# A change to a kernel

A Trainium2 kernel in raw Bass. Each change is traced through the code before it is run; then its result is given, and at the end why.

## The inputs

From the reference program:

~~~python
D_MODEL = 1024
BATCH = 1
SEQ = 256
DEPTH = 2
DEC_BATCH = 8
DEC_SEQ = 1
PAST_LEN = 1024
PAGE_SIZE = 128
N_A_LAYERS = DEPTH // 2
N_B_LAYERS = DEPTH - N_A_LAYERS
CHUNK = 128
GATE_WIDTH = 2 * D_MODEL
N_GATE_GROUPS = 8
GROUP_WIDTH = GATE_WIDTH // N_GATE_GROUPS
HEAD_DIM = 128
N_HEADS = D_MODEL // HEAD_DIM
ROT_DIM = HEAD_DIM // 4
ROPE_THETA = 500000.0
MOBA_BLOCK = 256
MOBA_TOPK = 3
Q_BLOCK = 64
N_EXPERT_GROUPS = 4
EXPERTS_PER_GROUP = 4
N_EXPERTS = N_EXPERT_GROUPS * EXPERTS_PER_GROUP
EXPERT_TOPK = 2
EXPERT_FF = D_MODEL // 2
EPS = 1e-6
kernel_name = 'hybrid_gmlp_moba_hmoe_step'
~~~

The reference program's inputs, by name, type and shape:

~~~text
x_prompt: float32 [1, 256, 1024]
x_sample: float32 [8, 1, 1024]
cache_k: float32 [80, 128, 8, 128]
cache_v: float32 [80, 128, 8, 128]
page_table: int32 [8, 8]
a_norm_g: float32 [1, 1024]
a_w_in: float32 [1, 1024, 4096]
a_ln_g: float32 [1, 2048]
a_ln_b: float32 [1, 2048]
a_w_s: float32 [1, 8, 128, 128]
a_b_s: float32 [1, 8, 128]
a_w_out: float32 [1, 2048, 1024]
kv_norm_g: float32 [1024]
w_kv: float32 [1024, 2048]
k_norm_g: float32 [128]
b_norm_g: float32 [1, 1024]
b_w_q: float32 [1, 1024, 1024]
q_norm_g: float32 [1, 128]
b_w_o: float32 [1, 1024, 1024]
moe_norm_g: float32 [2, 1024]
moe_w_rg: float32 [2, 1024, 4]
moe_b_rg: float32 [2, 4]
moe_w_re: float32 [2, 1024, 16]
moe_b_re: float32 [2, 16]
moe_w_gate: float32 [2, 16, 1024, 512]
moe_w_up: float32 [2, 16, 1024, 512]
moe_w_down: float32 [2, 16, 512, 1024]
~~~

## The kernel

This version passes the check below. Parts that the changes do not touch are left out, as marked.

~~~python
from contextlib import ExitStack
import concourse.bass as bass
from concourse import mybir
F32, I32 = mybir.dt.float32, mybir.dt.int32
ACT, ALU, AX = mybir.ActivationFunctionType, mybir.AluOpType, mybir.AxisListType
P = 128
D = 1024
KT = D // P
NP_TOK, NS = 256, 8
T = NP_TOK + NS
TILES = [(0, P), (P, P), (2 * P, NS)]
GW = 2 * D
# ... lines 13 to 20 left out
NE, NPAIR, EF = 16, 8, 512
FT = EF // P
NGRP, EPG = 4, 4
NPAGE, PAGE, NBLK = 8, 128, 4
CAP = 64
# ... lines 26 to 55 left out
    half = ROT // 2
# ... lines 57 to 96 left out
def program(nc, a, o):
    ctx = ExitStack()
    with ctx:
# ... lines 100 to 110 left out
        ident, ones, earlier = const("ident"), const("ones"), const("earlier")
# ... lines 112 to 157 left out
        hot = region(14700, 2, 3, 2 * CAP)
# ... lines 159 to 165 left out
        hg = region(12600, 2, KT, P)
        sg = region(9352, EF)
        he = region(9864, EF)
        heT = region(10376, FT, P)
# ... lines 170 to 187 left out
        heD = region(2376, FT, T)
# ... lines 189 to 218 left out
        PB = [ctx.enter_context(nc.psum_tensor(f"bank{i}", [P, 512], F32)) for i in range(8)]
# ... lines 220 to 229 left out
        def v_bank(j):
            return PB[V_BANKS[j]] if j < V_FIRST else PB[j % 2]
        def u_bank(j):
            return PB[j % 4]
        def y_bank(i, j):
            last_pair = isinstance(i, int) and i == NPAIR - 1
# ... lines 236 to 247 stand in the diff
            for s in range(first, first + slots):
                filled[s] += each * times
        def expert_stages(l):
            for name, first in (("gate", GATE0), ("up", UP0), ("down", DOWN0)):
                stage(f"{name}0_{l}", first[l])
            stage(f"gate_odd{l}", GATE_ODD[l], times=NPAIR // 2)
            stage(f"gate_even{l}", GATE_EVEN[l], times=NPAIR // 2 - 1)
# ... lines 255 to 261 stand in the diff
        expert_stages(0)
        def stage_at(name, slots, each=16):
            before[name] = list(filled)
            for s in slots:
                filled[s] += each
        for name in ("w_0", "w_1", "K0", "K1", "V0", "K2", "V1", "K3", "w_2", "V2", "K4", "V3", "K5", "V4", "K6", "V5",
                     "K7", "V6", "V7"):
            n = int(name[1:].replace("_", ""))
            if name[0] == "w":
                stage_at(name, W_QKV[n])
            else:
                stage_at(name, (K_SLOT if name[0] == "K" else V_SLOT)[n], each=64)
        stage_at("w_o", W_O)
        expert_stages(1)
        full = [sem(f"full{s}") for s in range(8)]
        def arrived(eng, name, slot, nth=1, each=16):
            eng.wait_ge(full[slot], before[name][slot] + each * nth)
# ... lines 279 to 281 left out
        xn_made, xn_turned, v_first = sem("xn_made"), sem("xn_turned"), sem("v_first")
# ... lines 283 to 299 left out
        lgT_made, lg_out, hr_out, hr_kept = (sem(n) for n in ["lgT_made", "lg_out", "hr_out", "hr_kept"])
        h_stored = sem("h_stored")
        half_read, HALVES_FROM = v_turned, CT // 4
        cleared = ws_masked
        soft_in, soft_out, chose_made, rank_out, many_set, moe_done = (sem(n) for n in [
            "soft_in", "soft_out", "chose_made", "rank_out", "many_set", "moe_done"])
        hx_made, HX = x_kept, KT
# ... lines 307 to 312 stand in the diff
        gr_load = [[sem(f"gr_load{l}{b}") for b in range(2)] for l in L2]
        silu_made, he_made, heT_out, heT_made = (pair_of(n) for n in ["silu_made", "he_made", "heT_out", "heT_made"])
        dr_lo, dr_hi, sT_made, y_out, y_added = (pair_of(n) for n in [
            "dr_lo", "dr_hi", "sT_made", "y_out", "y_added"])
        sD_made, hD_made, yD_out, yD_added = silu_made, he_made, y_out, y_added
        gcol_out, gcol_made, gD_out, gb_made = dr_lo, sT_made, heT_out, heT_made
        vecD = dr_hi
# ... lines 320 to 336 left out
        def slot(s, k):
            return W[:, s, :].rearrange("p (k n) -> p k n", k=k)
        @block.sync
        def _(sp):
            for t in range(2):
                sp.dma_start(xr[:, t, :], a["x_prompt"][0, t * P:(t + 1) * P, :]).then_inc(x_load[t], 16)
            sp.dma_start(xr[0:NS, 2, :], a["x_sample"].rearrange("b s d -> (b s) d")).then_inc(x_load[2], 16)
            w_in = w_rows(a["a_w_in"][0], KT)
            sp.dma_start(slot(0, 2)[:, 0, :], w_in[:, 0, GW:2 * GW]).then_inc(v_first, 16)
            sp.dma_start(slot(0, 2)[:, 1, :], w_in[:, 1, GW:2 * GW]).then_inc(full[0], 16)
            for q in range(1, 4):
                sp.dma_start(slot(q, 2), w_in[:, 2 * q:2 * q + 2, GW:2 * GW]).then_inc(full[q], 16)
            for q in range(4):
                sp.dma_start(slot(4 + q, 2), w_in[:, 2 * q:2 * q + 2, 0:GW]).then_inc(full[4 + q], 16)
            w_out = a["a_w_out"][0].rearrange("(c p) n -> p c n", p=P)
            sp.wait_ge(v_out, CT)
            for q in range(4):
                sp.wait_ge(ln_load, 32 * (q + 1))
                sp.dma_start(slot(q, 4), w_out[:, 4 * q:4 * q + 4, :]).then_inc(full[q], 16)
            def experts(layer):
                gate = a["moe_w_gate"][layer].rearrange("e (p k) n -> e p k n", k=KT)
                up = a["moe_w_up"][layer].rearrange("e (p k) n -> e p k n", k=KT)
                down = a["moe_w_down"][layer].rearrange("e (f p) n -> e p f n", p=P)
                def load(i, first, weights, k):
                    for e in range(2):
                        sp.dma_start(slot(first + e, k), weights[bass.ds(2 * i + e, 1)].rearrange("e p k n -> (e p) k n"))\
                            .then_inc(full[first + e], 16)
                load(0, GATE0[layer], gate, KT)
                if layer == 1:
                    sp.wait_ge(s_made, 4 * NS)
                load(0, UP0[layer], up, KT)
                if layer == 0:
                    sp.wait_ge(a_out, KT)
                else:
                    sp.wait_ge(pv_out, NS)
                load(0, DOWN0[layer], down, FT)
                if layer == 1:
                    sp.wait_ge(wo_out, KT)
                load(1, GATE_ODD[layer], gate, KT)
                def load_part(i, first, weights, k, part):
                    for e in range(2):
                        src = weights[2 * i + e:2 * i + e + 1].rearrange("e p k n -> (e p) k n")
                        sp.dma_start(slot(first + e, k)[:, part * k // 2:(part + 1) * k // 2, :],
                                     src[:, part * k // 2:(part + 1) * k // 2, :]).then_inc(full[first + e], 16)
                sp.wait_ge(half_read, HALVES_FROM + 2 * layer + 1)
                load_part(1, UP[layer], up, KT, 0)
                sp.wait_ge(gate_out[layer], 1)
                load_part(1, UP[layer], up, KT, 1)
                sp.wait_ge(half_read, HALVES_FROM + 2 * layer + 2)
                load_part(1, DOWN[layer], down, FT, 0)
                sp.wait_ge(up_out[layer], 1)
                load_part(1, DOWN[layer], down, FT, 1)
                sp.wait_ge(down_out[layer], 1)
                def load_pair(i, gate_slot):
                    sp.wait_ge(gate_out[layer], i - 1)
                    load(i, gate_slot, gate, KT)
                    sp.wait_ge(up_out[layer], i)
# ... lines 394 to 402 stand in the diff
                return ap.rearrange("(k p) n -> p k n", k=KT)
            w_kv = w_blocks(a["w_kv"])
            w_of = [w_blocks(a["b_w_q"][0]), w_kv[:, :, 0:D], w_kv[:, :, D:2 * D]]
            def load_half(m, half):
                s = W_QKV[m][half]
                sp.dma_start(slot(s, KT), w_of[m][:, :, 512 * half:512 * (half + 1)]).then_inc(full[s], 16)
            def load_pages(pool, slots, s, part):
                for g in range(4 * part, 4 * part + 4):
                    page = sp.value_load(pages[0:1, s * NPAGE + g:s * NPAGE + g + 1],
                                         min_val=0, max_val=pool.shape[0] - 1)
                    sp.dma_start(W[:, slots[s][part], (g % 4) * D:(g % 4 + 1) * D],
                                 pool[bass.ds(page, 1)].rearrange("a p h d -> (a p) (h d)"))\
                        .then_inc(full[slots[s][part]], 16)
            def load_k(s, part):
                load_pages(a["cache_k"], K_SLOT, s, part)
            def load_v(s, part):
                load_pages(a["cache_v"], V_SLOT, s, part)
            def load_w_o(part):
# ... lines 421 to 430 stand in the diff
                    (s_made, 6, load_v, 1, 0), (pv_out, 1, load_v, 1, 1),
                    (pv_out, 1, load_k, 3, 0), (unit_out, 6, load_k, 3, 1),
                    (s_made, 8, load_half, 2, 0), (s_made, 10, load_half, 2, 1),
                    (pv_out, 2, load_v, 2, 0), (pv_out, 2, load_v, 2, 1),
                    (unit_out, 8, load_k, 4, 0), (s_made, 12, load_k, 4, 1),
                    (s_made, 14, load_v, 3, 0), (pv_out, 3, load_v, 3, 1),
                    (pv_out, 3, load_k, 5, 0), (s_made, 16, load_k, 5, 1),
                    (unit_out, 10, load_v, 4, 0), (s_made, 18, load_v, 4, 1),
                    (pv_out, 4, load_k, 6, 0), (pv_out, 4, load_k, 6, 1),
                    (unit_out, 12, load_v, 5, 0), (s_made, 20, load_v, 5, 1),
                    (s_made, 22, load_k, 7, 0), (pv_out, 5, load_k, 7, 1),
# ... lines 442 to 444 left out
                sp.wait_ge(ready, n)
                if load in (load_half, load_k, load_v):
                    load(which, part)
                elif load is load_w_o:
                    load(part)
            sp.wait_ge(pv_out, NS - 1)
            experts(1)
            for t, (t0, n) in enumerate(TILES):
                sp.wait_ge(yr_made, t + 1)
                sp.wait_ge(yr_late, t + 1)
                dst = o["y_prompt"][0, t0:t0 + n, :] if t < 2 else o["y_sample"].rearrange("b s d -> (b s) d")
                sp.dma_start(dst, yr[0:n, t, :]).then_inc(y_stored, 16)
            sp.wait_ge(y_stored, 16 * 3)
            sp.wait_ge(stored, 16 * 4)
            sp.wait_ge(k_stored, 16 * 5)
        @block.gpsimd
        def _(pool):
            arrived(pool, "v", 0)
# ... lines 463 to 499 left out
            def moe(l):
# ... lines 501 to 516 left out
                with pool.If(flag <= LIMIT):
                    for i in range(2, NPAIR):
# ... lines 519 to 540 left out
        def _(act):
# ... lines 542 to 592 left out
            def moe(l, then):
# ... lines 594 to 607 left out
                def copy_hg(i, b):
                    act.wait_ge(turned[l], 2 * i - 1)
                    nc.scalar.activation(hg[:, b, 0:KT // 2, :], PB[0][:, :].rearrange("p (k s) -> p k s", s=P),
                                         ACT.Copy).then_inc(hg_lo[l], 1)
                load_table(ACT.Silu)
                act.wait_ge(first_out, FIRST_OUT + 2 * l + 1)
                nc.scalar.activation(gr[:, 0, 0:512], PB[0][:, :], ACT.Copy).then_inc(rows_lo, 1)
                act.wait_ge(first_turned, FIRST_OUT + 2 * l + 1)
                nc.scalar.activation(hg[:, 0, 0:KT // 2, :], PB[0][:, :].rearrange("p (k s) -> p k s", s=P), ACT.Copy)\
                    .then_inc(first_lo, 1)
# ... lines 618 to 638 stand in the diff
                    def all_tokens(i):
                        for c in range(2 * FT):
                            act.wait_ge(gD_out[l], i * (2 * FT) + c + 1)
                            wait_for(act, hD_made[l], i * (2 * FT) + c)
                            nc.scalar.activation(sgD, PB[c % 2][:, 0:T], ACT.Silu).then_inc(sD_made[l], 1)
                    all_tokens(0)
                    with act.Fori(1, NPAIR) as i:
# ... lines 646 to 715 left out
            for s in range(1, NS + 1):
# ... lines 717 to 732 left out
                elif s == 3:
                    keep_values(8)
                elif s == 4:
# ... lines 736 to 771 left out
        def _(pe):
            mm, tr = nc.tensor.matmul, nc.tensor.transpose
# ... lines 774 to 814 left out
            def turn_mixing():
# ... lines 816 to 823 left out
                mm(PB[2][0:NS, 0:NG], ones[0:1, 0:NS], wsr[0:1, :, 0], start=True, stop=True).then_inc(ws_turned, 1)
            def turn_v(j):
# ... lines 826 to 833 left out
                for t, (t0, n) in enumerate(TILES):
                    last = tr(PB[4 + t][0:n, (j % 4) * P:(j % 4 + 1) * P], vT[:, j, t0:t0 + n], ident)
                if j % 4 == 3:
                    last.then_inc(v_turned, 1)
            def mix(g):
# ... lines 839 to 843 left out
                for i in range(2):
                    for t, (t0, n) in enumerate(TILES):
                        to = PB[4 + g % 2][:, (2 * i + t) * P:(2 * i + t + 1) * P] if t < 2 else \
                            PB[6 + g % 2][:, i * NS:(i + 1) * NS]
                        last = mm(to, vr[0:n, t, (2 * g + i) * P:(2 * g + i + 1) * P],
                                  wsT[:, g, :] if t < 2 else d8[0:NS, g, :], start=True, stop=True)
                last.then_inc(mix_out, 1)
            def w_in_product(base, j, k, bank):
                return mm(bank[:, 0:T], slot(base + k // 2, 2)[:, k % 2, j * P:(j + 1) * P], hT[:, k, :],
                          start=(k == 0), stop=(k == KT - 1))
            for k in range(KT):
                h_ready(k)
                if k == 0:
                    pe.wait_ge(v_first, 16)
                elif k == 1 or k % 2 == 0:
                    arrived(pe, "v", k // 2)
# ... lines 860 to 875 left out
            for j in range(CT):
                if j >= 4:
                    pe.wait_ge(u_gelu, j - 3)
                elif j >= 2:
# ... lines 880 to 882 left out
                for k in range(KT):
                    if j == 0 and k % 2 == 0:
                        arrived(pe, "u", 4 + k // 2)
# ... lines 886 to 892 left out
            for j in range(KT):
# ... lines 894 to 897 left out
                for c in range(CT):
                    if j == 0 and c % 2 == 0:
                        pe.wait_ge(um_made, c + 2)
                    if j == 0:
                        if c % 4 == 0:
                            arrived(pe, "wout", c // 4)
                    last = mm(PB[j % 2][:, 0:T], slot(c // 4, 4)[:, c % 4, j * P:(j + 1) * P], vT[:, c, :],
# ... lines 905 to 913 left out
            def keep_clock(n):
                for _ in range(n):
                    mm(PB[1][:, 0:P], ident, ident, start=True, stop=True)
            def turn_y(k):
                pe.wait_ge(moe_done, KT + k + 1)
                for t, (t0, n) in enumerate(TILES):
                    last = tr(PB[3 * (k // 4) + t][0:n, (k % 4) * P:(k % 4 + 1) * P], xT[:, k, t0:t0 + n], ident)
                if k % 4 == 3:
                    last.then_inc(y_turned, 1)
            def moe(l):
                def weights_of(i, odd, nth):
# ... lines 925 to 931 stand in the diff
                              ident[0:32 + NGRP + NE, 0:32 + NGRP + NE])
                last.then_inc(lg_out, 1)
                keep_clock(8)
                pe.wait_ge(chose_made, l + 1)
                ranks = PB[2][:, 256:256 + 3 * NE]
                mm(ranks, earlier, chose.rearrange("p t e -> p (t e)"), start=True, stop=False)
                mm(ranks[:, NE:3 * NE].rearrange("p (t e) -> p t e", t=2), ones,
                   bc(chose[:, 0:1, :], [P, 2, NE]), start=False, stop=False)
                mm(ranks[:, 2 * NE:3 * NE], ones, chose[:, 1, :], start=False, stop=True).then_inc(rank_out, 1)
                keep_clock(3)
                def first_rows():
                    pe.wait_ge(hr_kept, 6 * l + 6)
                    pe.wait_ge(hot_made[l], 1)
                    for half in range(2):
                        for t, (t0, n) in enumerate(TILES):
                            last = mm(PB[half][:, :], hot[0:n, 0, t, :], hr[0:n, t, 512 * half:512 * (half + 1)],
                                      start=(t == 0), stop=(t == 2))
                        last.then_inc(first_out, 1)
                    for half, kept in ((0, rows_lo), (1, rows_hi)):
                        pe.wait_ge(kept, FIRST_HG + l + 1)
                        for k in range(KT // 2):
                            last = tr(PB[half][:, k * P:(k + 1) * P], gr[:, 0, (4 * half + k) * P:(4 * half + k + 1) * P], ident)
                        last.then_inc(first_turned, 1)
                def owners(i, b):
                    pe.wait_ge(hot_made[l], max(i, 1) + 1 if isinstance(i, int) else i + 1)
                    if not (isinstance(i, int) and i == 1):
                        pe.wait_ge(owner_made[l], max(i, 1) if isinstance(i, int) else i)
                    for t in range(3):
                        last = mm(PB[7][:, 0:3], hot[:, b, t, :], marks[:, b, t, :], start=(t == 0), stop=(t == 2))
                    last.then_inc(owner_out[l], 1)
                def turn_rows(n, b):
                    pe.wait_ge(gr_load[l][b], 16 * (n + 1))
                    for half in range(2):
                        for k in range(KT // 2):
                            last = tr(PB[half][:, k * P:(k + 1) * P],
                                      gr[:, b, (4 * half + k) * P:(4 * half + k + 1) * P], ident)
                        last.then_inc(turned[l], 1)
# ... lines 969 to 972 left out
                with pe.If(flag <= LIMIT):
                    def scatter(i, blocks=range(KT)):
                        if blocks[0] == 0:
                            pe.wait_ge(dr_lo[l], i + 1)
                            pe.wait_ge(dr_hi[l], i + 1)
                            pe.wait_ge(sT_made[l], i + 1)
                        for j in blocks:
                            if isinstance(i, int) and i == NPAIR - 1:
                                if j >= 2:
                                    pe.wait_ge(moe_done, l * KT + j - 1)
                            elif j >= 4:
                                pe.wait_ge(y_added[l], i * KT + j - 3)
                            last = mm(y_bank(i, j)[:, 0:T], dr[:, j, :], sT, start=True, stop=True)
                            last.then_inc(y_out[l], 1)
                            if l == 0 and isinstance(i, int) and i == NPAIR - 1 and j >= 2:
                                sum_square(1, sqB, j - 2)
                            if l == 1 and isinstance(i, int) and i == NPAIR - 1 and j >= 2:
                                turn_y(j - 2)
                    def pair(i, odd, nth):
                        first, last_pair = (isinstance(i, int) and i == n for n in (0, NPAIR - 1))
                        if first:
                            pe.wait_ge(first_lo, FIRST_HG + l + 1)
                        else:
                            pe.wait_ge(hg_lo[l], i)
                            pe.wait_ge(hg_hi[l], i)
                        gate, up, down = weights_of(i, odd, nth)
                        for (base, name, fill), bank, out in ((gate, PB[2], gate_out), (up, PB[3], up_out)):
                            for e in range(2):
                                arrived(pe, name, base + e, fill)
                            if not first:
                                pe.wait_ge(he_made[l], i)
                            for k in range(KT):
                                if first and k == KT // 2:
                                    pe.wait_ge(first_hi, FIRST_HG + l + 1)
                                for e in range(2):
                                    last = mm(bank[64 * e:64 * e + 64, :], hg[:, int(odd), k, CAP * e:CAP * (e + 1)],
                                              slot(base + e, KT)[:, k, :], start=(k == 0), stop=(k == KT - 1))
# ... lines 1010 to 1012 left out
                            if not first:
                                scatter(i - 1, range(0, KT // 2) if out is gate_out else range(KT // 2, KT))
                        if first:
                            owners(0, 0)
                        pe.wait_ge(he_made[l], i + 1)
                        if not first:
                            pe.wait_ge(y_added[l], i * KT - 3)
                        for f in range(FT):
                            last = tr(PB[6][:, f * P:(f + 1) * P], he[:, f * P:(f + 1) * P], ident)
                        last.then_inc(heT_out[l], 1)
                        if not first:
                            pe.wait_ge(y_added[l], i * KT)
                        if first:
                            turn_rows(0, 1)
                        if not (isinstance(i, int) and i >= NPAIR - 2):
                            owners(i + 2, int(odd))
                        if not (first or last_pair):
                            turn_rows(nth - int(odd), 1 - int(odd))
                        for e in range(2):
                            arrived(pe, down[1], down[0] + e, down[2])
                        pe.wait_ge(heT_made[l], i + 1)
                        if not first:
                            pe.wait_ge(dr_lo[l], i)
                            pe.wait_ge(dr_hi[l], i)
                        for f in range(FT):
                            for half in range(2):
                                for e in range(2):
                                    last = mm(PB[4 + half][64 * e:64 * e + 64, :], heT[:, f, CAP * e:CAP * (e + 1)],
# ... lines 1041 to 1053 stand in the diff
                        sum_square(1, sqB, KT - 1)
                    else:
                        turn_y(KT - 2)
                        turn_y(KT - 1)
                with pe.Else():
                    pe.wait_ge(h_stored, 48 * (l + 1))
                    pe.wait_ge(gr_load[l][1], 16)
                    pe.wait_ge(first_lo, FIRST_HG + l + 1)
                    pe.wait_ge(first_hi, FIRST_HG + l + 1)
                    for k in range(KT):
                        if k >= 2:
                            pe.wait_ge(hg_hi[l], k - 1)
                        for t, (t0, n) in enumerate(TILES):
                            last = tr(PB[k % 2][:, t0:t0 + n], hr[0:n, t, k * P:(k + 1) * P], ident[0:n, 0:n])
                        last.then_inc(turned[l], 1)
                    pe.wait_ge(hg_hi[l], KT)
                    def all_tokens(i, odd, nth):
                        for e in range(2):
                            pe.wait_ge(gb_made[l], i * 2 + e + 1)
                            for t, (t0, n) in enumerate(TILES):
                                last = mm(PB[7][:, t0:t0 + n], gb[0:n, t, :], ident[0:n, 0:n], start=True, stop=True)
                            last.then_inc(gcol_out[l], 1)
# ... lines 1076 to 1081 stand in the diff
                                for base, bank in ((gate[0], PB[f % 2]), (up[0], PB[2 + f % 2])):
                                    for k in range(KT):
                                        last = mm(bank[:, 0:T], slot(base + e, KT)[:, k, f * P:(f + 1) * P], hT[:, k, :],
                                                  start=(k == 0), stop=(k == KT - 1))
                                    if e == 1 and f == FT - 1 and base == gate[0]:
                                        last.then_inc(gate_out[l], 1)
                                last.then_inc(gD_out[l], 1)
                            pe.wait_ge(hD_made[l], i * (2 * FT) + (e + 1) * FT)
                            for j in range(KT):
                                c = e * KT + j
                                wait_for(pe, yD_added[l], i * (2 * KT) + (c - 1 if c >= 2 else 0))
                                for f in range(FT):
                                    last = mm(PB[4 + j % 2][:, 0:T], slot(down[0] + e, FT)[:, f, j * P:(j + 1) * P], heD[:, f, :],
                                              start=(f == 0), stop=(f == FT - 1))
                                last.then_inc(yD_out[l], 1)
                        pe.wait_ge(yD_out[l], i * (2 * KT) + 2 * KT)
                        if isinstance(i, int) and i == 0:
                            pe.sem_inc(half_read, 2)
                        pe.sem_inc(up_out[l], 1)
                        pe.sem_inc(down_out[l], 1)
                    all_tokens(0, False, None)
                    with pe.Fori(0, NPAIR // 2 - 1) as j:
                        all_tokens(2 * j + 1, True, j + 1)
                        all_tokens(2 * j + 2, False, j + 1)
                    all_tokens(NPAIR - 1, True, NPAIR // 2)
# ... lines 1107 to 1114 left out
            def sample_part(m, h, h_base, banks):
                for half in range(2):
                    arrived(pe, f"w_{m}", W_QKV[m][half])
                    for k in range(KT):
# ... lines 1119 to 1121 left out
                        last = mm(banks[half][32 * c:32 * c + 32, :], h[:, k, T - 32:T], slot(W_QKV[m][half], KT)[:, k, :],
                                  start=(k < 4), stop=(k >= 4), tile_position=(0, 32 * c))
                last.then_inc(part_out, 1)
            def sample_sum(m, banks):
                pe.wait_ge(part_kept, 2 * m + 2)
                for half in range(2):
                    last = mm(banks[half][0:NS, :], const("sum4"), parts[m][:, half, :], start=True, stop=True)
                last.then_inc(sum_out, 1)
            def project(u, ks):
                m, half, t = unit(u)
                if ks[0] == 0:
                    if 10 > u >= 2 and u != 9:
                        pe.wait_ge(unit_normed, u - 1)
                    elif u == 9:
                        pe.wait_ge(vs_kept, 2)
                    elif u >= 10:
                        pe.wait_ge(vr_kept, u - 9)
                    arrived(pe, f"w_{m}", W_QKV[m][half])
                h = hk if m else hq
                for k in ks:
                    last = mm(PB[u % 2][:, :], h[:, k, t * P:(t + 1) * P], slot(W_QKV[m][half], KT)[:, k, :],
# ... lines 1143 to 1146 left out
            def turn(u):
# ... lines 1148 to 1150 left out
                for h in range(4):
                    last = tr(PB[2][:, h * P:(h + 1) * P], rw[:, u % 2, h * HD:(h + 1) * HD], ident)
                last.then_inc(turn_out, 1)
            def queries(s, half):
                mm(PB[6 + half][:, :], bc(ident[0:NS, s:s + 1], [NS, P]), q_s[0:NS, 512 * half:512 * (half + 1)],
# ... lines 1156 to 1167 left out
            mm(PB[5][:, 0:H * NS], ones[0:NS, :], ownx[0:NS, :, :].rearrange("p h s -> p (h s)"), start=True, stop=True)\
# ... lines 1169 to 1175 left out
            def prompt_logits(h):
# ... lines 1177 to 1181 left out
                mm(PB[0][:, 0:P], kq[:, H + h, 0:P], kq[:, h, 0:P], start=True, stop=True)
                mm(PB[0][:, P:3 * P], kq[:, H + h, P:2 * P], kq[:, h, 0:2 * P], start=True, stop=True).then_inc(ps_out, 1)
# ... lines 1184 to 1204 left out
            for s in range(1, NS + 1):
# ... lines 1206 to 1213 left out
                tr(PB[5][0:H, 128:256], pmx, ident).then_inc(pm_turned, 1)
# ... lines 1215 to 1222 left out
                mm(PB[3][:, 256:264], ones[0:H, :], dg[0:H, :], start=True, stop=True).then_inc(mb_out, 1)
# ... lines 1224 to 1234 left out
                mm(PB[5][:, 264:272], ones, rsum, start=True, stop=True).then_inc(den_out, 1)
# ... lines 1236 to 1291 left out
        def _(dve):
# ... lines 1293 to 1353 left out
            def norm_v(b):
                dve.wait_ge(ln_load, 32 * (b + 1))
                for t, (_, n) in enumerate(TILES):
                    part = vr[0:n, t, 512 * b:512 * (b + 1)]
                    ran(v.tensor_scalar(part, part, mv[0:n, t, 0:1], vrstd[0:n, t:t + 1], ALU.subtract, ALU.mult))
                settle()
                for i, op in ((0, ALU.mult), (1, ALU.add)):
                    for t, (_, n) in enumerate(TILES):
                        part = vr[0:n, t, 512 * b:512 * (b + 1)]
# ... lines 1363 to 1387 left out
            def moe(l, then):
# ... lines 1389 to 1430 left out
                def slots_of(i, b):
                    v.tensor_tensor(hot[:, b, :, :].rearrange("p t (e s) -> p t e s", e=2),
                                    bc(const("iota").unsqueeze(1).unsqueeze(1), [P, 3, 2, CAP]),
                                    bc(rank[:, :, bass.ds(2 * i, 2)].unsqueeze(3), [P, 3, 2, CAP]), ALU.is_equal)\
# ... lines 1435 to 1446 left out
                def onehot(i, b):
                    dve.wait_ge(owner_out[l], max(i - 1, 2) if isinstance(i, int) else i - 1)
                    v.tensor_copy(marks[:, b, :, 0:2], gates[:, :, bass.ds(2 * i, 2)])
                    slots_of(i, b)
                def owner_rows(i, b, n):
                    dve.wait_ge(owner_out[l], i + 1 if not (isinstance(i, int) and i == 1) else 1)
                    if not (isinstance(i, int) and i <= 2):
# ... lines 1454 to 1456 left out
                def copy_hg(i, b):
                    dve.wait_ge(turned[l], 2 * i)
                    v.tensor_copy(hg[:, b, KT // 2:KT, :], PB[1][:, :].rearrange("p (k s) -> p k s", s=P))\
                        .then_inc(hg_hi[l], 1)
# ... lines 1461 to 1463 left out
                v.tensor_copy(hg[:, 0, KT // 2:KT, :], PB[1][:, :].rearrange("p (k s) -> p k s", s=P)).then_inc(first_hi, 1)
                owner_rows(1, 1, 0)
                dve.wait_ge(many_set, l + 1)
                flag = dve.value_load(many[P - 1:P, 0:1], min_val=0, max_val=T)
                with dve.If(flag <= LIMIT):
                    def add_y(i, blocks=range(KT)):
                        for j in blocks:
                            dve.wait_ge(y_out[l], i * KT + j + 1)
                            v.tensor_tensor(xT[:, j, :], xT[:, j, :], y_bank(i, j)[:, 0:T], ALU.add).then_inc(
# ... lines 1473 to 1485 stand in the diff
                            dve.wait_ge(g_load, 16 * (SMALL_LOADS + 5 + l))
                        dve.wait_ge(owner_made[l], max(i + 1, 2) if known else i + 1)
                        for e in range(2):
                            last = v.tensor_scalar(sT[64 * e:64 * e + 64, :], places[64 * e:64 * e + 64, :],
                                                   owner[64 * e:64 * e + 64, b, 2:3], owner[64 * e:64 * e + 64, b, e:e + 1],
                                                   ALU.is_equal, ALU.mult)
                        last.then_inc(sT_made[l], 1)
                        if known and i == 0:
                            onehot(2, 0)
                            copy_hg(1, 1)
                        if not (known and i >= NPAIR - 2):
                            dve.wait_ge(sT_made[l], i + 1)
                            owner_rows(i + 2, b, n + b)
                        if not (known and i in (0, NPAIR - 1)):
                            copy_hg(i + 1, 1 - b)
                        if not (known and i >= NPAIR - 3):
                            onehot(i + 3, 1 - b)
                        dve.wait_ge(down_out[l], i + 1)
                        v.tensor_copy(*rows_of(1)).then_inc(dr_hi[l], 1)
                    pair(0, 0, 0)
                    with dve.Fori(0, NPAIR // 2 - 2) as j:
                        pair(2 * j + 1, 1, j)
                        pair(2 * j + 2, 0, j + 1)
                    for i in range(NPAIR - 3, NPAIR):
                        pair(i, i % 2, i // 2)
                    add_y(NPAIR - 1)
                    then()
                with dve.Else():
                    for k in range(KT):
                        dve.wait_ge(turned[l], k + 1)
                        v.tensor_copy(hT[:, k, :], PB[k % 2][:, 0:T]).then_inc(hg_hi[l], 1)
                    dve.wait_ge(hg_hi[l], KT)
                    own_steps = Chain(dve, vecD[l])
                    def all_tokens(i):
                        own_steps.base, own_steps.n = i * (2 * FT), 0
                        for e in range(2):
# ... lines 1522 to 1524 left out
                            wait_for(dve, hD_made[l], i * (2 * FT) + e * FT)
# ... lines 1526 to 1528 left out
                            for f in range(FT):
                                dve.wait_ge(sD_made[l], i * (2 * FT) + e * FT + f + 1)
# ... lines 1531 to 1538 left out
                    with dve.Fori(1, NPAIR) as i:
# ... lines 1540 to 1548 left out
            def keys(s, n):
# ... lines 1550 to 1556 left out
                k_slot = K_SLOT[s][g // 4]
                if n in (0, 8):
                    arrived(dve, f"K{s}", k_slot, each=64)
# ... lines 1560 to 1605 left out
            v.tensor_tensor(ownx[0:NS], bc(own8[0:NS, :].unsqueeze(2), [NS, H, NS]),
                            bc(ident[0:NS, 0:NS].unsqueeze(1), [NS, H, NS]), ALU.mult).then_inc(own_in, 1)
# ... lines 1608 to 1614 left out
            for s in range(1, NS + 1):
# ... lines 1616 to 1641 left out
                def maxima():
                    dve.wait_ge(pm_turned, s)
                    link(v.tensor_reduce(hm[0:H, :], PB[5][0:H, 128:256], AX.X, ALU.max))
                    v.tensor_scalar(dg[0:H, :], ident[0:H, 0:H], hm[0:H, 0:1], None, ALU.mult).then_inc(dg_made, 1)
# ... lines 1646 to 1671 left out
                for n in range(2 * NPAGE):
# ... lines 1673 to 1681 left out
                    if n in prompt_after:
                        part, nth = prompt_after[n]
# ... lines 1684 to 1720 left out
~~~

## The check

Each version is built for the chip and then run in the instruction-level simulator with its race detector on. The run must end, and the outputs must be finite and agree with the reference within bounds. A version can fail by a data race, a semaphore race, a deadlock, NaN or inf, wrong values, a read of memory that it has not written, or a refusal by the build. The simulator fills memory that was never written with NaN and refuses most reads of bytes that still belong to an earlier tile. The race detector takes semaphore waits and drains, with what follows from them, as order. Queue order serves between TensorE's matmuls and transposes, except in the row-tile case below; on another engine it does not order a compute instruction's write after an earlier compute instruction's read, whatever the distance. It also counts as data races, when nothing orders them, two engines on one PSUM bank and 32-partition quadrant, reads included; two matmuls from different row tiles of one tiling mode into one bank and quadrant; and two Pool instructions in which different Q7 cores both read or both write the same 16 partitions, the cores being counted from each operand's start partition. A wait on an engine's compute instruction covers its earlier compute instructions. Most reads of SBUF or PSUM bytes last written under another tensor's name are refused, padding included.

## Change 1, to the kernel above

~~~diff
--- before.py
+++ after.py
@@ -236,12 +236,12 @@
             return PB[(6, 7)[j % 2] if last_pair else (6, 7, 0, 1)[j % 4]]
         def unit(u):
             return u // 4, u % 4 // 2, u % 2
-        GATE0, UP0, DOWN0 = (4, 2), (6, 6), (0, 4)
-        GATE_ODD, GATE_EVEN, UP, DOWN = (2, 0), (0, 4), (4, 2), (6, 6)
-        W_QKV = [(0, 1), (2, 3), (7, 1)]
-        W_O = (1, 0)
-        K_SLOT = [(4, 5), (6, 7), (1, 5), (4, 2), (3, 5), (6, 2), (4, 0), (6, 7)]
-        V_SLOT = [(0, 4), (6, 0), (6, 0), (4, 0), (7, 3), (1, 5), (3, 2), (4, 5)]
+        GATE0, UP0, DOWN0 = (4, 4), (6, 0), (0, 6)
+        GATE_ODD, GATE_EVEN, UP, DOWN = (2, 2), (0, 6), (4, 4), (6, 0)
+        W_QKV = [(2, 3), (4, 5), (1, 3)]
+        W_O = (3, 2)
+        K_SLOT = [(6, 7), (0, 1), (3, 7), (6, 4), (5, 7), (0, 4), (6, 2), (0, 1)]
+        V_SLOT = [(2, 6), (0, 2), (0, 2), (6, 2), (1, 5), (3, 7), (5, 4), (6, 7)]
         filled, before = [0] * 8, {}
         def stage(name, first, slots=2, each=16, times=1):
             before[name] = list(filled)
@@ -255,7 +255,8 @@
             stage(f"up_early{l}", UP[l])
             stage(f"up{l}", UP[l], times=NPAIR - 1)
             stage(f"down_early{l}", DOWN[l])
-            stage(f"down{l}", DOWN[l], times=NPAIR - 1)
+            stage(f"down{l}", DOWN[l], times=NPAIR - 2)
+            stage(f"down_last{l}", GATE_EVEN[l])
         stage("v", 0, 4)
         stage("u", 4, 4)
         stage("wout", 0, 4)
@@ -307,6 +308,7 @@
         first_out, FIRST_OUT = xn_made, 3
         first_lo, first_hi, FIRST_HG = ss0_made, rms0_made, 2
         rows_lo, rows_hi, first_turned = eps_set, wr_made, ws_turned
+        last_lo = v_first
         gate_out, up_out, down_out = (pair_of(n) for n in ["gate_out", "up_out", "down_out"])
         hot_made, owner_out, owner_made, turned, hg_lo, hg_hi = (pair_of(n) for n in [
             "hot_made", "owner_out", "owner_made", "turned", "hg_lo", "hg_hi"])
@@ -394,9 +396,24 @@
                     load(i, UP[layer], up, KT)
                     sp.wait_ge(down_out[layer], i)
                     load(i, DOWN[layer], down, FT)
-                with sp.Fori(1, NPAIR // 2) as j:
+                with sp.Fori(1, NPAIR // 2 - 1) as j:
                     load_pair(2 * j, GATE_EVEN[layer])
                     load_pair(2 * j + 1, GATE_ODD[layer])
+                sp.wait_ge(gate_out[layer], NPAIR - 3)
+                load(NPAIR - 2, GATE_EVEN[layer], gate, KT)
+                sp.wait_ge(up_out[layer], NPAIR - 2)
+                load(NPAIR - 2, UP[layer], up, KT)
+                sp.wait_ge(gate_out[layer], NPAIR - 2)
+                load(NPAIR - 1, GATE_ODD[layer], gate, KT)
+                sp.wait_ge(down_out[layer], NPAIR - 2)
+                load(NPAIR - 2, DOWN[layer], down, FT)
+                sp.wait_ge(up_out[layer], NPAIR - 1)
+                load(NPAIR - 1, UP[layer], up, KT)
+                sp.wait_ge(gate_out[layer], NPAIR - 1)
+                for part, landed in ((0, last_lo), (1, None)):
+                    for e in range(2):
+                        s, e16 = GATE_EVEN[layer] + e, 2 * NPAIR - 2 + e
+                        sp.dma_start(slot(s, FT)[:, 2 * part:2 * part + 2, :], down[e16, :, 2 * part:2 * part + 2, :])                            .then_inc(landed or full[s], 16)
             sp.wait_ge(u_out, CT)
             experts(0)
             def w_blocks(ap):
@@ -421,10 +438,10 @@
                 sp.dma_start(slot(W_O[part], 4), a["b_w_o"][0].rearrange("(h p) n -> p h n", p=P)[:, 4 * part:4 * part + 4, :])\
                     .then_inc(full[W_O[part]], 16)
             for ready, n, load, which, part in (
-                    (gate_out[0], NPAIR - 1, load_half, 0, 0), (gate_out[0], NPAIR - 1, load_half, 0, 1),
-                    (gate_out[0], NPAIR, load_half, 1, 0), (gate_out[0], NPAIR, load_half, 1, 1),
+                    (gate_out[0], NPAIR, load_half, 0, 0), (gate_out[0], NPAIR, load_half, 0, 1),
+                    (up_out[0], NPAIR, load_half, 1, 0), (up_out[0], NPAIR, load_half, 1, 1),
                     (page_load, 16, None, 0, 0),
-                    (up_out[0], NPAIR, load_k, 0, 0), (up_out[0], NPAIR, load_k, 0, 1),
+                    (down_out[0], NPAIR - 1, load_k, 0, 0), (down_out[0], NPAIR - 1, load_k, 0, 1),
                     (down_out[0], NPAIR, load_k, 1, 0), (down_out[0], NPAIR, load_k, 1, 1),
                     (unit_out, 2, load_v, 0, 0), (s_made, 2, load_v, 0, 1),
                     (unit_out, 4, load_k, 2, 0), (s_made, 4, load_k, 2, 1),
@@ -618,21 +635,31 @@
                 act.wait_ge(many_set, l + 1)
                 flag = act.value_load(many[P - 1:P, 0:1], min_val=0, max_val=T)
                 with act.If(flag <= LIMIT):
-                    def pair(i, b, last=False):
+                    def gate(i):
                         act.wait_ge(gate_out[l], i + 1)
                         nc.scalar.activation(sg, PB[2][:, :], ACT.Silu).then_inc(silu_made[l], 1)
+                    def keep_heT(i):
                         act.wait_ge(heT_out[l], i + 1)
                         nc.scalar.activation(heT, PB[6][:, :].rearrange("p (f s) -> p f s", f=FT), ACT.Copy)\
                             .then_inc(heT_made[l], 1)
-                        if not last:
-                            copy_hg(i + 1, 1 - b)
+                    def keep_down(i):
                         act.wait_ge(down_out[l], i + 1)
                         nc.scalar.activation(*rows_of(0), ACT.Copy).then_inc(dr_lo[l], 1)
+                    def pair(i, b):
+                        gate(i)
+                        keep_heT(i)
+                        copy_hg(i + 1, 1 - b)
+                        keep_down(i)
                     with act.Fori(0, NPAIR // 2 - 1) as q:
                         pair(2 * q, 0)
                         pair(2 * q + 1, 1)
-                    pair(NPAIR - 2, 0)
-                    pair(NPAIR - 1, 1, last=True)
+                    gate(NPAIR - 2)
+                    keep_heT(NPAIR - 2)
+                    copy_hg(NPAIR - 1, 1)
+                    gate(NPAIR - 1)
+                    keep_down(NPAIR - 2)
+                    keep_heT(NPAIR - 1)
+                    keep_down(NPAIR - 1)
                     then()
                 with act.Else():
                     act.wait_ge(hg_hi[l], KT)
@@ -925,7 +952,8 @@
                     if isinstance(i, int) and i == 0:
                         return (GATE0[l], f"gate0_{l}", 1), (UP0[l], f"up0_{l}", 1), (DOWN0[l], f"down0_{l}", 1)
                     gate = (GATE_ODD[l], f"gate_odd{l}", nth) if odd else (GATE_EVEN[l], f"gate_even{l}", nth)
-                    return gate, (UP[l], f"up{l}", i), (DOWN[l], f"down{l}", i)
+                    down = (GATE_EVEN[l], f"down_last{l}", 1) if isinstance(i, int) and i == NPAIR - 1 else (DOWN[l], f"down{l}", i)
+                    return gate, (UP[l], f"up{l}", i), down
                 pe.wait_ge(lgT_made, l + 1)
                 for t, (t0, n) in enumerate(TILES):
                     last = tr(PB[2][0:n, t * by_token:t * by_token + 32 + NGRP + NE], lgT[0:32 + NGRP + NE, t0:t0 + n],
@@ -1041,13 +1069,63 @@
                                               slot(down[0] + e, FT)[:, f, 512 * half:512 * (half + 1)],
                                               start=(f == 0), stop=(f == FT - 1))
                         last.then_inc(down_out[l], 1)
+                    def last_pairs():
+                        i6, i7 = NPAIR - 2, NPAIR - 1
+                        (gate6, up6, down6), (gate7, up7, down7) = weights_of(i6, False, NPAIR // 2 - 1), weights_of(i7, True, NPAIR // 2)
+                        def hidden(w, bank, b, out):
+                            for e in range(2):
+                                arrived(pe, w[1], w[0] + e, w[2])
+                            for k in range(KT):
+                                for e in range(2):
+                                    last = mm(bank[64 * e:64 * e + 64, :], hg[:, b, k, CAP * e:CAP * (e + 1)],
+                                              slot(w[0] + e, KT)[:, k, :], start=(k == 0), stop=(k == KT - 1))
+                            last.then_inc(out, 1)
+                        def turn_hidden(i):
+                            pe.wait_ge(he_made[l], i + 1)
+                            pe.wait_ge(y_added[l], i * KT - 3)
+                            for f in range(FT):
+                                last = tr(PB[6][:, f * P:(f + 1) * P], he[:, f * P:(f + 1) * P], ident)
+                            last.then_inc(heT_out[l], 1)
+                            pe.wait_ge(y_added[l], i * KT)
+                        def project_down(i, w):
+                            pe.wait_ge(heT_made[l], i + 1)
+                            pe.wait_ge(dr_lo[l], i)
+                            pe.wait_ge(dr_hi[l], i)
+                            for f in range(FT):
+                                if i == i7 and f == 0:
+                                    pe.wait_ge(last_lo, 16 + 32 * (l + 1))
+                                elif f == 0 or i == i7 and f == FT // 2:
+                                    for e in range(2):
+                                        arrived(pe, w[1], w[0] + e, w[2])
+                                for half in range(2):
+                                    for e in range(2):
+                                        last = mm(PB[4 + half][64 * e:64 * e + 64, :], heT[:, f, CAP * e:CAP * (e + 1)],
+                                                  slot(w[0] + e, FT)[:, f, 512 * half:512 * (half + 1)],
+                                                  start=(f == 0), stop=(f == FT - 1))
+                            last.then_inc(down_out[l], 1)
+                        pe.wait_ge(hg_lo[l], i6)
+                        pe.wait_ge(hg_hi[l], i6)
+                        pe.wait_ge(he_made[l], i6)
+                        hidden(gate6, PB[2], 0, gate_out[l])
+                        scatter(NPAIR - 3, range(0, KT // 2))
+                        hidden(up6, PB[3], 0, up_out[l])
+                        scatter(NPAIR - 3, range(KT // 2, KT))
+                        turn_hidden(i6)
+                        turn_rows(NPAIR // 2 - 1, 1)
+                        pe.wait_ge(hg_lo[l], i7)
+                        pe.wait_ge(hg_hi[l], i7)
+                        hidden(gate7, PB[2], 1, gate_out[l])
+                        project_down(i6, down6)
+                        scatter(i6)
+                        hidden(up7, PB[3], 1, up_out[l])
+                        turn_hidden(i7)
+                        project_down(i7, down7)
                     pair(0, False, None)
                     with pe.Fori(0, NPAIR // 2 - 2) as j:
                         pair(2 * j + 1, True, j + 1)
                         pair(2 * j + 2, False, j + 1)
                     pair(NPAIR - 3, True, NPAIR // 2 - 1)
-                    pair(NPAIR - 2, False, NPAIR // 2 - 1)
-                    pair(NPAIR - 1, True, NPAIR // 2)
+                    last_pairs()
                     scatter(NPAIR - 1)
                     if l == 0:
                         sum_square(1, sqB, KT - 2)
@@ -1076,6 +1154,8 @@
                             gate, up, down = weights_of(i, odd, nth)
                             for first, name, fill in (gate, up, down):
                                 arrived(pe, name, first + e, fill)
+                            if isinstance(i, int) and i == NPAIR - 1 and e == 0:
+                                pe.wait_ge(last_lo, 16 + 32 * (l + 1))
                             for f in range(FT):
                                 c = e * FT + f
                                 wait_for(pe, hD_made[l], i * (2 * FT) + (c - 1 if c >= 2 else 0))
@@ -1473,13 +1553,16 @@
                                 moe_done if isinstance(i, int) and i == NPAIR - 1 else y_added[l], 1)
                     def pair(i, b, n):
                         known = isinstance(i, int)
-                        if not (known and i == 0):
+                        if known and i == NPAIR - 1:
+                            add_y(i - 1)
+                        elif not (known and i == 0):
                             add_y(i - 1, range(0, KT // 2))
                         dve.wait_ge(silu_made[l], i + 1)
                         dve.wait_ge(up_out[l], i + 1)
                         v.tensor_tensor(he, sg, PB[3][:, :], ALU.mult).then_inc(he_made[l], 1)
                         if not (known and i == 0):
-                            add_y(i - 1, range(KT // 2, KT))
+                            if not (known and i == NPAIR - 1):
+                                add_y(i - 1, range(KT // 2, KT))
                         else:
                             dve.wait_ge(owner_out[l], 2)
                             v.tensor_copy(owner[:, 0, :], PB[7][:, 0:3]).then_inc(owner_made[l], 1)
~~~

### Trace

1. The hunks, in order.
- Slot constants: layer 1's expert slots and all attention slots of `W` move; layer 0's first components stay.
- Stages: `down{l}` drops to 6 fills; `down_last{l}` is one fill of `GATE_EVEN[l]`.
- `last_lo = v_first`: a semaphore reused.
- sync: the loop ends at pair 5; pairs 6 and 7 are loaded explicitly, pair 7's down weights in two halves into the `GATE_EVEN` slots.
- sync: the attention loads' first waits change.
- ACT: pair 7's `gate` moves before pair 6's `keep_down`.
- PE: `weights_of`, `last_pairs` (banks 0 to 7), and a wait in the dense branch.
- DVE: pair 7 runs the whole of `add_y(6)` before `he`.

2. Slot map. Layer 0 was gate0 4,5; up0 6,7; down0 0,1; odd 2,3; even 0,1; up 4,5; down 6,7, and stays so. For layer 1 the change maps old slots 0→2, 1→3, 2→4, 3→5, 4→6, 5→7, 6→0, 7→1. Checking: `W_QKV` (0,1),(2,3),(7,1) becomes (2,3),(4,5),(1,3), and `W_O` (1,0) becomes (3,2). K: (4,5)→(6,7), (6,7)→(0,1), (1,5)→(3,7), (4,2)→(6,4), (3,5)→(5,7), (6,2)→(0,4), (4,0)→(6,2), (6,7)→(0,1). V: (0,4)→(2,6), (6,0)→(0,2) twice, (4,0)→(6,2), (7,3)→(1,5), (1,5)→(3,7), (3,2)→(5,4), (4,5)→(6,7). Layer 1: 2→4, 6→0, 4→6, 0→2, 4→6, 2→4, 6→0. All are one permutation, so every reuse inside attention and into layer 1 keeps its guard. Only the edge out of layer 0 is new.

3. That edge. `w_0` in 2,3 overwrites odd gates, last read by gate 7: wait `gate_out[0]` 8. `w_1` in 4,5 overwrites up 7: `up_out[0]` 8. K0 in 6,7 overwrites down 6, now the last user of `DOWN`: `down_out` 7. K1 in 0,1 overwrites pair 7's down: `down_out` 8. Each wait matches the last reader. In the dense branch `down_out` is raised after a pair's `yD_out`, and that holds as well.

4. sync's loads. `Fori(1, 3)` covers pairs 2 to 5. Gate 6 waits `gate_out` 5 (pairs 0..4 read). Up 6 waits `up_out` 6. Gate 7 waits `gate_out` 6, so pair 5 is read. Down 6 waits `down_out` 6. Up 7 waits `up_out` 7. Down 7 over gate 6 waits `gate_out` 7. No overwrite comes early.

5. Counts on `full`. Odd gates: pairs 1,3,5,7, nth 1..4. Even: 2,4,6, nth 1..3, then one `down_last`. Up: the early half plus 7 fills. Down: the early half plus 6, pairs 1..6. In `down_last` part 0 raises `last_lo` and only part 1 raises `full[s]`, so each slot gets exactly the 16 staged. For layer 0 slot 0 the stage order is down0, even three times, `down_last`, the order of the loads.

6. Can `last_lo` be met by the wrong increments? `v_first` gets 16 at the start, consumed by `pe.wait_ge(v_first, 16)`. Each layer adds two DMAs of 16: 48 after layer 0, 80 after layer 1. The waits are `16 + 32 * (l + 1)`, 48 and 80, thus the full sum. The Trainium skill's DMA page warns that increments of two DMAs sharing a semaphore may mix; waiting for the total is immune. Layer 1's increments are issued after `gate_out[1]` 7, well after layer 0's wait. The increments of layer 0 follow `gate_out[0]` 7, after the wait for 16. Closed by these numbers.

7. Shape of the new DMA: `down[e16, :, 2*part:2*part+2, :]` with experts 14 and 15 is [128, 2, 1024]; `slot(s, FT)[:, 2*part:..., :]` is the same. Part 0 holds f = 0,1; part 1 f = 2,3. `project_down` for pair 7 waits `last_lo` at f = 0 and `arrived` for both slots at f = 2. For pair 6 the `elif` takes `arrived` at f = 0 with `down` fill 6. No unread half is used. The dense branch takes `arrived` per expert and `last_lo` at e = 0, covering both experts' first halves.

8. PE over banks 2 and 3. Gate 6 and up 6 follow `he_made` 6. Does gate 7 overwrite bank 2 under ACT's silu of pair 6? `turn_hidden(i6)` has waited `he_made` 7, and DVE makes that after `silu_made` 7 and after reading bank 3. Both banks are free for gate 7 and up 7.

9. Banks 6, 7, 0, 1. `scatter(5)` sends j = 4 last to bank 6; `turn_hidden(6)` waits `y_added` 45, which is that block, then 48 before `turn_rows(3, 1)` writes banks 0 and 1. Banks 0 and 1 had also been read by copy 6: `hg_lo`, `hg_hi` 6 were waited. `scatter(6)` needs banks 6 (`heT_made` 7, in `project_down`), 0 and 1 (`hg_lo`, `hg_hi` 7), 7 (`y_added` 48). It waits `dr_lo`, `dr_hi`, `sT_made` 7, and its own j ≥ 4 waits `y_added` 49 on. `turn_hidden(7)` waits 53, then 56. `scatter(7)` uses banks 6 and 7 after `heT_made` 8 and 56. The omitted `owners(i + 2)` for pairs 6 and 7 was already skipped by `NPAIR - 2`. The old `turn_rows(nth - int(odd), 1 - int(odd))` for pair 6 was `turn_rows(3, 1)`, as now.

10. Banks 4 and 5: `project_down(6)` waits `dr_lo`, `dr_hi` 6; `project_down(7)` waits 7. The readers, ACT and DVE, are out by then.

11. SBUF buffers reused. `sg` for pair 7: ACT waits `gate_out` 8, raised by PE after `he_made` 7, so DVE has read `sg`. `he` for pair 7: DVE has waited `y_out` 56, raised by PE matmuls behind the turns of pair 6, and the Trainium skill's TensorE page states that matmuls complete in order. `heT` for pair 7: `heT_out` 8 comes after `project_down(6)`. `dr` for pair 7: `down_out` 8 comes after `scatter(6)`. `sT` for pair 7: after `add_y(6)`. `hg[:, 1]` is rewritten once `turned` shows pair 5's products done.

12. Could the new order lock? ACT: gate 6, heT 6, copy 7, gate 7, down 6, heT 7, down 7. PE: gate 6, up 6, turn 6, rows 7, gate 7, down 6, scatter 6, up 7, turn 7, down 7. Gate 7 needs copy 7 from ACT (before its gate 7) and from DVE pair 6 (before its wait for `down_out` 7). Gate 7's weights need `gate_out` 6 and, ahead of it in sync's order, `up_out` 6. DVE pair 7 first runs `add_y(6)`, which PE feeds before up 7; `scatter(6)` needs `dr_hi` 7 from DVE pair 6 and `dr_lo` 7 from ACT, after gate 7. Up 7's weights need `up_out` 7. Down 7 needs `gate_out` 7. No cycle. Dense: gate 7's load waits `gate_out` 6 and down 6's waits `down_out` 6, both from pair 5, so pair 6 gets its weights.

13. DVE `add_y` totals: pair 6's 8 blocks are all added in pair 7's opening, and the later half is suppressed by the inner `if`. No block is doubled or dropped; `y_added` ends at 56.

14. Weighing. Left-out lines might name a slot by number. The riskiest new access is pair 7's down load over gate 6's slots with its split arrival; `sp.wait_ge(gate_out[layer], NPAIR - 1)` closes the overwrite, and `last_lo` at 48 and 80 together with `arrived` at f = 2 closes the read. Every traced place closes, so the forecast is a pass.

Verdict before the run: it passes the check (chance of passing: 88 in 100).

### Result

The version passed the check. It also gave the right result on a Trainium2 chip.

## Why change 1 passed

A near version failed with a semaphore race:

~~~text
SemaphoreRace: PE (I-4436) waits for semaphore $100 full0 >= 112, which can be met by SP (I-167) (incremented it to 112) and also by SP (I-169) (incremented it to 128): on hardware the wait may pass after either.
~~~

From that version to this one (the hunks that bear on the fault; one other is left out):

~~~diff
--- before.py
+++ after.py
@@ -257,5 +257,5 @@
             stage(f"down_early{l}", DOWN[l])
             stage(f"down{l}", DOWN[l], times=NPAIR - 2)
-            stage(f"down_last{l}", GATE_EVEN[l], each=32)
+            stage(f"down_last{l}", GATE_EVEN[l])
         stage("v", 0, 4)
         stage("u", 4, 4)
@@ -309,4 +309,5 @@
         first_lo, first_hi, FIRST_HG = ss0_made, rms0_made, 2
         rows_lo, rows_hi, first_turned = eps_set, wr_made, ws_turned
+        last_lo = v_first
         gate_out, up_out, down_out = (pair_of(n) for n in ["gate_out", "up_out", "down_out"])
         hot_made, owner_out, owner_made, turned, hg_lo, hg_hi = (pair_of(n) for n in [
@@ -410,6 +411,8 @@
                 load(NPAIR - 1, UP[layer], up, KT)
                 sp.wait_ge(gate_out[layer], NPAIR - 1)
-                load_part(NPAIR - 1, GATE_EVEN[layer], down, FT, 0)
-                load_part(NPAIR - 1, GATE_EVEN[layer], down, FT, 1)
+                for part, landed in ((0, last_lo), (1, None)):
+                    for e in range(2):
+                        s, e16 = GATE_EVEN[layer] + e, 2 * NPAIR - 2 + e
+                        sp.dma_start(slot(s, FT)[:, 2 * part:2 * part + 2, :], down[e16, :, 2 * part:2 * part + 2, :])                            .then_inc(landed or full[s], 16)
             sp.wait_ge(u_out, CT)
             experts(0)
@@ -950,5 +953,5 @@
                         return (GATE0[l], f"gate0_{l}", 1), (UP0[l], f"up0_{l}", 1), (DOWN0[l], f"down0_{l}", 1)
                     gate = (GATE_ODD[l], f"gate_odd{l}", nth) if odd else (GATE_EVEN[l], f"gate_even{l}", nth)
-                    down = (GATE_EVEN[l], f"down_last{l}", 2) if isinstance(i, int) and i == NPAIR - 1 else (DOWN[l], f"down{l}", i)
+                    down = (GATE_EVEN[l], f"down_last{l}", 1) if isinstance(i, int) and i == NPAIR - 1 else (DOWN[l], f"down{l}", i)
                     return gate, (UP[l], f"up{l}", i), down
                 pe.wait_ge(lgT_made, l + 1)
@@ -1090,7 +1093,9 @@
                             pe.wait_ge(dr_hi[l], i)
                             for f in range(FT):
-                                if i == i6 and f == 0 or i == i7 and f % 2 == 0:
+                                if i == i7 and f == 0:
+                                    pe.wait_ge(last_lo, 16 + 32 * (l + 1))
+                                elif f == 0 or i == i7 and f == FT // 2:
                                     for e in range(2):
-                                        arrived(pe, w[1], w[0] + e, f // 2 + 1 if i == i7 else w[2])
+                                        arrived(pe, w[1], w[0] + e, w[2])
                                 for half in range(2):
                                     for e in range(2):
~~~

Pair 7's down weights arrive in two halves in each `GATE_EVEN` slot, and PE starts on the first half before the second is due. With no wait between the DMAs of the two halves, that needs a separate completion count per half. The change raises `last_lo` for part 0 and `full[s]` for part 1: `.then_inc(landed or full[s], 16)`.

The near version put both halves on `full[s]` through `load_part`, staged `each=32`. For slot 0 in layer 0 the count is v 16, w_out 32, down0 48, three even gates 96, first half 112, second half 128. PE's wait for 112 is the first-half wait; I-167 brings the count to 112 and I-169 to 128. Both DMAs are in flight with no wait between them, so partial increments of the second could fill the count. The rule is in the message, and the Trainium skill's DMA page gives the mechanism: up to 16 engines increment separately.

Now PE waits `last_lo` for 48 or 80, the full total of every DMA issued on that semaphore so far (the first `v` load's 16 and 32 per layer), and `arrived` at `f == FT // 2` for one staged fill (112 in layer 0), which only the second half's DMA on that slot can complete. Reusing `v_first` is safe because its wait for 16 is passed before `gate_out` reaches 7. The near version on a chip: not run.

The trace in hindsight. The forecast was right. Steps 5 to 7 decided it: each half has its own count, and the waits for 48 and 80 are full totals. The near version's message confirms the count for slot 0 in layer 0: 96 after the even gates, so `full0` reaches 112 with the one staged fill. The left-out-lines doubt in step 14 is settled for the inputs run, including on the chip.

To carry over. When one load is split so that a consumer can start on its first part, check that each wait for a part can be met only by that part's DMA, or asks for the full total of every DMA in flight on that semaphore, or that every increment it does not count is ordered after the wait or after the increments it counts.
